# A change to a kernel

A Trainium2 kernel in Tile for eight cores. Each change is traced through the code before it is run; then its result is given, and at the end why.

## The inputs

From the reference program:

~~~python
D_MODEL = 2048
BATCH = 1
SEQ = 1024
DEPTH = 1
GRID_W = 64
CTX_LEN = 256
Q_BLOCK = 128
HEAD_DIM = 128
BRANCH_W = 512
N_BRANCHES = 4
MIX_W = N_BRANCHES * BRANCH_W
A_HEADS = 4
A_KV_HEADS = 2
B_HEADS = 4
NA_KH = 8
NA_KW = 16
C_HEADS = 4
C_KV_HEADS = 2
WINDOW = 128
D_HEADS = 4
MLA_KV_RANK = 512
MLA_NOPE = 128
MLA_ROPE = 64
MLA_V = 128
MLA_QK = MLA_NOPE + MLA_ROPE
ROPE_THETA = 10000.0
EPS = 1e-6
IN_SPLITS = (
    A_HEADS * HEAD_DIM, A_KV_HEADS * HEAD_DIM, A_KV_HEADS * HEAD_DIM, BRANCH_W,
    B_HEADS * HEAD_DIM, B_HEADS * HEAD_DIM, B_HEADS * HEAD_DIM, BRANCH_W,
    C_HEADS * HEAD_DIM, C_KV_HEADS * HEAD_DIM, C_KV_HEADS * HEAD_DIM, BRANCH_W,
    D_HEADS * MLA_QK, MLA_KV_RANK, MLA_ROPE, BRANCH_W,
)
IN_COLS = sum(IN_SPLITS)
kernel_name = 'hybrid_parallel_heads_flow_block'
_drawn_inputs = setup_float32
def setup_float32(seed: int = 0) -> dict:
    key = jax.random.key(0)
    ks = jax.random.split(key, 22)
    f32 = jnp.float32
    def normal(k, shape, scale=1.0):
        return scale * jax.random.normal(k, shape, f32)
    def gain(k, shape):
        return 1.0 + 0.05 * jax.random.normal(k, shape, f32)
    D = D_MODEL
    return {
        'x': normal(ks[0], (BATCH, SEQ, D)),
        'c': normal(ks[1], (BATCH, D)),
        'ctx': normal(ks[2], (BATCH, CTX_LEN, D)),
        'c_ctx': normal(ks[3], (D,)),
        'norm_g': gain(ks[4], (DEPTH, D)),
        'w_ada': normal(ks[5], (DEPTH, D, 3 * D), 0.5 * D ** -0.5),
        'b_ada': normal(ks[6], (DEPTH, 3 * D), 0.01),
        'w_in': normal(ks[7], (DEPTH, D, IN_COLS), D ** -0.5),
        'w_out': normal(ks[8], (DEPTH, MIX_W, D), MIX_W ** -0.5),
        'a_q_g': gain(ks[9], (DEPTH, HEAD_DIM)),
        'a_k_g': gain(ks[10], (DEPTH, HEAD_DIM)),
        'b_q_g': gain(ks[11], (DEPTH, HEAD_DIM)),
        'b_k_g': gain(ks[12], (DEPTH, HEAD_DIM)),
        'b_rpb': normal(ks[13], (DEPTH, B_HEADS, 2 * NA_KH - 1, 2 * NA_KW - 1), 0.1),
        'c_q_g': gain(ks[14], (DEPTH, HEAD_DIM)),
        'c_k_g': gain(ks[15], (DEPTH, HEAD_DIM)),
        'c_sink': normal(ks[16], (DEPTH, C_HEADS), 0.5),
        'd_q_g': gain(ks[17], (DEPTH, MLA_QK)),
        'd_k_g': gain(ks[18], (DEPTH, MLA_QK)),
        'd_kv_g': gain(ks[19], (DEPTH, MLA_KV_RANK)),
        'd_w_uk': normal(ks[20], (DEPTH, MLA_KV_RANK, D_HEADS * MLA_NOPE), MLA_KV_RANK ** -0.5),
        'd_w_uv': normal(ks[21], (DEPTH, MLA_KV_RANK, D_HEADS * MLA_V), MLA_KV_RANK ** -0.5),
    }
def setup_float32(seed=0):
    import zlib
    import numpy as np
    out = dict(_drawn_inputs(seed))
    spreads = {}
    factors = {'ctx': 5.967,
     'norm_g': 8.0,
     'b_ada': 8.0,
     'a_q_g': 8.0,
     'a_k_g': 8.0,
     'b_q_g': 8.0,
     'b_k_g': 8.0,
     'b_rpb': 8.0,
     'c_q_g': 8.0,
     'c_k_g': 8.0,
     'c_sink': 8.0,
     'd_q_g': 8.0,
     'd_k_g': 8.0,
     'd_kv_g': 8.0,
     'd_w_uk': 8.0}
    for name, (base, spread) in spreads.items():
        noise = np.random.default_rng([zlib.crc32(name.encode()), seed]).standard_normal(out[name].shape)
        drawn = base * np.exp(spread * noise) if base else spread * noise
        out[name] = __import__('jax').numpy.asarray(drawn.astype(out[name].dtype))
    for name, factor in factors.items():
        out[name] = (out[name] * factor).astype(out[name].dtype)
    return out
def setup_inputs():
    return {k: jnp.asarray(v).astype(jnp.bfloat16) for k, v in setup_float32(0).items()}
~~~

## The kernel

This version passes the check below. Parts that the changes do not touch are left out, as marked.

~~~python
import ml_dtypes
import numpy as np
from concourse import bass, mybir
from concourse.libnrt import PhysicalAddress, get_dma_mask_from_physical, logical_to_physical_core_id
BF = mybir.dt.bfloat16
FP = mybir.dt.float16
F32 = mybir.dt.float32
ACTF = mybir.ActivationFunctionType
ALU = mybir.AluOpType
AX = mybir.AxisListType
ds = bass.ds
EPS = 1e-6
# ... lines 13 to 15 left out
B_PAIRS = [(j, k) for j in range(4) for k in B_TILES[j]]
# ... lines 17 to 50 left out
        for i, dl in enumerate((-1, 1)):
# ... lines 52 to 55 left out
def kernel(tc, ins, outs):
    nc = tc.nc
    out = outs[0]
    V, S, T, G = nc.vector, nc.scalar, nc.tensor, nc.gpsimd
# ... lines 60 to 63 left out
    hp = (pid // 2) % 2
# ... lines 65 to 85 left out
    with P as P:
        def sb(shape, dt, name):
            return P.tile(shape, dt, name=name)
        mod = sb([128, 8, 8], F32, "mod")
# ... lines 90 to 92 left out
        sac = sb([128, 2, 3, 256], FP, "sac")
        ra = sb([128, 10, 256], FP, "ra")
        rc = sb([128, 7, 256], FP, "rc")
        sbb = sb([128, 5, 256], FP, "sbb")
# ... lines 97 to 101 left out
        epst = sb([128, 1], F32, "epst")
# ... lines 103 to 109 left out
        t2b = sb([128, 6, 128], BF, "t2b")
        snk = sb([128, 1], F32, "snk")
        mbt = sb([128, len(B_PAIRS), 128], BF, "mbt")
        mct = sb([128, 2, 128], BF, "mct")
        W1 = P.tile([128, 16, 512], BF, name="W1", tag="wb")
        def rsqrt(o, ss):
            S.activation(o, ss, ACTF.Sqrt, bias=epst[:, 0:1])
            V.reciprocal(o, o)
        right = tc.sbuf_pool(name="right", bufs=1, side="right")
        RP = right.__enter__()
        W3 = RP.tile([128, 16, 512], BF, name="W3", tag="wa3")
        hT = RP.tile([128, 16, 640], FP, name="hT")
# ... lines 122 to 127 left out
        hS = rt([128, 16, 256], FP, "hS")
        hD = rt([128, 16, 128], FP, "hD")
# ... lines 130 to 147 left out
        ) as cc, tc.manual_schedule(engines=engines):
# ... lines 149 to 177 left out
            with st_pool as SP, tc.psum_pool(name="ps_start", bufs=1) as PS:
# ... lines 179 to 238 left out
                def stats(t):
                    xn = SP.tile([128, 2048], FP, name="xn", bufs=3)
                    xns[t] = xn
                    S.activation(xn[:], xb[t][:], ACTF.Square, scale=2048.0 ** -0.5, accum_out=ssx[:, t:t + 1])
                    rsqrt(rsx[:, t:t + 1], ssx[:, t:t + 1])
                    V.tensor_scalar(xn[:], xb[t][:], rsx[:, t:t + 1], None, ALU.mult)
                def transp(t):
                    xn = xns[t]
                    for hf in range(2):
                        pt = PS.tile([128, 8, 128], FP, name="pt", tag="tr", bufs=3)
                        for k8 in range(8):
                            k = hf * 8 + k8
                            T.transpose(pt[:, k8, :], xn[:, k * 128:(k + 1) * 128], identf[:])
                        V.tensor_copy(hT[:, hf * 8:(hf + 1) * 8, t * 128:(t + 1) * 128], pt[:])
# ... lines 253 to 259 left out
                def gains(which):
                    for c0, c1 in which:
                        pg = PS.tile([128, 512], F32, name="pg", tag="tr", bufs=3)
                        T.matmul(pg[:, 0:c1 - c0], orow[:], row[:, c0:c1], start=True, stop=True)
                        if c0 == 0:
                            V.tensor_scalar(gq[:, 0:384], pg[:, 0:384], 128.0 ** -0.5, None, ALU.mult)
                            V.tensor_scalar(gq[:, 384:512], pg[:, 384:512], 192.0 ** -0.5, None, ALU.mult)
                        elif c0 == 512:
                            V.tensor_scalar(gq[:, 512:576], pg[:, 0:64], 192.0 ** -0.5, None, ALU.mult)
                            V.tensor_copy(grow[:, 576:960], pg[:, 64:448])
                        elif c0 == 960:
                            V.tensor_copy(grow[:, 960:1152], pg[:, 0:192])
                            V.tensor_copy(snk[:], pg[:, 192:193])
                        else:
                            V.tensor_copy(grow[:, c0:c1], pg[:, 0:c1 - c0])
                stats(4)
                transp(4)
                stats(0)
                transp(0)
                gains([(512, 960), (960, 1154)])
                for c4 in range(4):
                    ada(c4)
                smv = sm[:].rearrange("p (kk w) -> p kk w", kk=2)
                for kk in range(2):
                    V.tensor_scalar(smv[:, kk, 0:2], pa[2 + kk][:], b1[:, kk:kk + 1], ct[:, 32 + kk:33 + kk], ALU.add, ALU.mult)
                    last = V.tensor_scalar(smv[:, kk, 2:4], pa[kk][:], ct[:, 34 + kk:35 + kk], None, ALU.add)
                for c2 in range(2):
                    for i, off in enumerate((512, 4096, 768, 4352)):
                        load_w(W3[:, :, i * 128:(i + 1) * 128], j * 128 + off, 128, c2)
                bulk(out=uk[:, :, 0:128], in_=kp(ins["d_w_uk"][0][:, ds(h * 128, 128)]))
                bulk(out=uk[:, :, 128:256], in_=kp(ins["d_w_uv"][0][:, ds(h * 128, 128)]))
                for c2 in range(2):
                    for i, off in enumerate((0, 3584, 1536, 2048)):
                        load_w(W1[:, :, i * 128:(i + 1) * 128], h * 128 + off, 128, c2)
# ... lines 294 to 296 left out
                cc.remote_dma_broadcast_einops(mod[:], sm[:], remote_sem=s_mod, repeat="R p f -> S p R f")
                cc.wait_inc(s_mod, 16, acquire=[mod[:]])
                for i in range(2):
                    o = i * 128
                    G.tensor_tensor(t1k[:, :, o:o + 128], rk[:, :, 0:128], bc(gk[:, o:o + 128], 2), ALU.mult)
                    G.tensor_tensor(t2k[:, :, o:o + 64], rk[:, :, 128:192], bc(gk[:, o + 64:o + 128], 2), ALU.mult)
                    G.tensor_tensor(t2k[:, :, o + 64:o + 128], rk[:, :, 192:256], bc(gk[:, o:o + 64], 2), ALU.mult)
                G.tensor_tensor(t1r[:], rr[:, 0:64], gkd[:, 128:192], ALU.mult)
# ... lines 305 to 310 stand in the diff
                    G.tensor_tensor(t1q[:, :, o:o + 128], rq[:, :, 0:128], bc(gq[:, o:o + 128], 4), ALU.mult)
                    G.tensor_tensor(t2q[:, :, o:o + 64], rq[:, :, 128:192], bc(gq[:, o + 64:o + 128], 4), ALU.mult)
                    G.tensor_tensor(t2q[:, :, o + 64:o + 128], rq[:, :, 192:256], bc(gq[:, o:o + 64], 4), ALU.mult)
                G.tensor_copy(t1q[:, :, 256:512], bc(gq[:, 256:512], 4))
# ... lines 315 to 340 stand in the diff
            flip = rt([128, 128], BF, "flip")
            tall = rt([128, 1152], BF, "tall")
            tall2 = rt([128, 1152], BF, "tall2")
            nc.sync.dma_start(out=mct[:].rearrange("p a b -> p (a b)"), in_=mc_d[ds(u, 1), :, :].rearrange("a p f -> (a p) f"))
            nc.sync.dma_start(out=mbt[:].rearrange("p a b -> p (a b)"), in_=mb_d[ds(u, 1), :, :].rearrange("a p f -> (a p) f"))
            Wg = RP.tile([128, 16, 512], BF, name="Wg", tag="wa3")
            for c2 in range(2):
                for i, off in enumerate((1024, 4608, 6464, 3072)):
                    load_w(Wg[:, :, i * 128:(i + 1) * 128], h * 128 + off, 128, c2)
            mid = tc.sbuf_pool(name="mid", bufs=1)
# ... lines 351 to 355 left out
            sg = sb([128, 4, 512], BF, "sg")
# ... lines 357 to 359 left out
            vd = sb([128, 10, 128], BF, "vd")
            xr = sb([128, 4, 512], BF, "xr")
            for t in range(4):
                nc.sync.dma_start(out=xr[:, t, :], in_=ins["x"][0, ds(u * ((7 - 2 * t) * 128) + t * 128, 128), ds(h * 512, 512)])
            with tc.sbuf_pool(name="work", bufs=2) as WK, tc.psum_pool(name="ps_proj", bufs=1) as PS:
                def acc():
                    return PS.tile([128, 512], F32, name="acc", tag="acc", bufs=6)
                def trp():
                    return PS.tile([128, 1024], FP, name="trp", tag="trp", bufs=2)
                clock = [0.0]
                pending = []
                def tick(w):
                    clock[0] += w
                    while pending and pending[0][0] <= clock[0]:
                        pending.pop(0)[1]()
# ... lines 375 to 377 left out
                def group(items):
                    for c in range(2):
                        for ps, lhs, rhs, n in items:
# ... lines 381 to 394 stand in the diff
                                    ps[:, 0:nh * 128].rearrange("p (a b) -> p a b", b=128),
                                    r[:, 0:nh].unsqueeze(2).broadcast_to([128, nh, 128]), ALU.mult)
                def rope_heads(outap, n, t2, nh, hd):
                    half = hd // 2
                    v = WK.tile([128, 256], FP, name="ropev")
# ... lines 400 to 402 left out
                    V.tensor_tensor(v3[:, :, 0:half], n3[:, :, half:hd], t3[:, :, 0:half], ALU.mult)
                    V.tensor_tensor(v3[:, :, half:hd], n3[:, :, 0:half], t3[:, :, half:hd], ALU.mult)
                    V.tensor_tensor(outap, outap, v[:, 0:nh * hd], ALU.add)
                stages = []
                def lat(i):
                    st = {}
                    def mm():
                        st["ps"], st["pk"] = acc(), acc()
                        lhs = (lambda k: hD[:, k, :]) if i == 0 else (lambda k: hT[:, k, 512:640])
# ... lines 412 to 414 left out
                        return []
                    def vec():
                        ps, pk = st["ps"], st["pk"]
# ... lines 418 to 424 stand in the diff
                        sq2 = WK.tile([128, 64], F32, name="sq2")
                        S.activation(sq2[:], pk[:, 0:64], ACTF.Square, scale=192.0 ** -0.5,
                                     accum_out=sd[:, i, 576:578].bitcast(F32))
                        if i == 0:
                            kr = WK.tile([128, 64], FP, name="kr")
                            S.copy(kr[:], pk[:, 0:64])
                            V.tensor_tensor(sd[:, i, 512:576], kr[:], t1r[:], ALU.mult)
                            rope_heads(sd[:, i, 512:576], kr[:], t2r[:], 1, 64)
                        else:
                            V.tensor_tensor(sd[:, i, 512:576], pk[:, 0:64], gkd[:, 128:192], ALU.mult)
                        V.memset(sd[:, i, 578:580], 0.0)
                    def tr():
                        tp = trp()
                        for k in range(4):
                            T.transpose(tp[:, k * 128:(k + 1) * 128], st["n"][:, k * 128:(k + 1) * 128], identf[:])
                        V.tensor_copy(sd[:, i, 0:512], tp[:, 0:512])
                        if i == 0:
                            def mk_d(r):
                                res = []
                                for x in range(8):
                                    d = r ^ x
                                    if r < 2:
                                        res.append((d, sd_[:], rd_[:, 2 * r:2 * r + 2, :], s_d))
                                    else:
                                        res.append((d, sd_[:, 0, :], rd_[:, r + 2, :], s_d))
                                return res
                            send_arms(mk_d)
                            cc.wait_inc(s_d, 96, acquire=[rd_[:]])
                    return mm, vec, tr
                def kv(i):
                    st = {}
                    def mm():
                        st["ps"] = acc()
                        lhs = (lambda k: hT[:, k, 512:640]) if i == 0 else (lambda k: hS[:, k, (i - 1) * 128:i * 128])
                        return [(st["ps"][:], lhs, lambda k: W3[:, k, :], 512)]
# ... lines 460 to 467 stand in the diff
                        if i == 0:
                            V.tensor_tensor(kk_[:], n[:, 0:256], gk[:, 0:256], ALU.mult)
# ... lines 470 to 476 stand in the diff
                        for b in range(2):
                            T.transpose(tp[:, b * 128:(b + 1) * 128], st["kk"][:, b * 128:(b + 1) * 128], identf[:])
                        V.tensor_copy(sac[:, :, i, 0:128], tp[:, 0:256].rearrange("p (a b) -> p a b", b=128))
                        if i == 2:
                            send_arms(mk_ac)
                            cc.wait_inc(s_ac, 128, acquire=[ra[:], rc[:]])
                    return mm, vec, tr
                def mk_ac(r):
# ... lines 485 to 487 left out
                    for d in order:
                        if hps == 0:
                            res.append((d, sac[:, 0, :, :], ra[:, us * 3:us * 3 + 3, :], s_ac))
                        else:
                            res.append((d, sac[:, 0, 1:3, :], ra[:, 6 + us * 2:8 + us * 2, :], s_ac))
                        if d % 2 == us:
                            if hps == 0:
                                res.append((d, sac[:, 1, :, :], rc[:, 0:3, :], s_ac))
                            else:
                                res.append((d, sac[:, 1, 1:3, :], rc[:, 3:5, :], s_ac))
                        elif hps == 0:
                            res.append((d, sac[:, 1, 0, :], rc[:, 5, :], s_ac))
                        else:
                            res.append((d, sac[:, 1, 2, :], rc[:, 6, :], s_ac))
                    return res
                def q1(t):
                    st = {}
                    def mm():
                        st["ps"] = acc()
                        return [(st["ps"][:], lambda k: hT[:, k, t * 128:(t + 1) * 128], lambda k: W1[:, k, :], 512)]
# ... lines 508 to 515 stand in the diff
                        stt(V, kb[:], ps[:, 384:512], r[:, 3:4], gk[:, 256:384], ALU.mult, ALU.mult)
                        qq = WK.tile([128, 384], FP, name="qq", bufs=4)
                        V.tensor_tensor(qq[:], n[:], t1q[:, t, 0:384], ALU.mult)
                        rope_heads(qq[:, 0:256], n[:, 0:256], t2q[:, t, 0:256], 2, 128)
                        st["qq"], st["kb"] = qq, kb
                    def tr():
                        tp = trp()
                        for b in range(3):
                            T.transpose(tp[:, b * 128:(b + 1) * 128], st["qq"][:, b * 128:(b + 1) * 128], identf[:])
                        T.transpose(tp[:, 384:512], st["kb"][:], identf[:])
                        V.tensor_copy(qT[:, 0:3, t * 128:(t + 1) * 128], tp[:, 0:384].rearrange("p (a b) -> p a b", b=128))
                        S.copy(sbb[:, t, 0:128], tp[:, 384:512])
                    return mm, vec, tr
                def q2(t):
                    st = {}
                    def mm():
                        st["ps"] = acc()
                        return [(st["ps"][:, 0:320], lambda k: hT[:, k, t * 128:(t + 1) * 128], lambda k: W2[:, k, :], 320)]
                    def vec():
                        p2 = st["ps"]
# ... lines 536 to 545 stand in the diff
                        st["qq"] = qq
                    def tr():
                        tp = trp()
                        T.transpose(tp[:, 0:128], st["qq"][:, 0:128], identf[:])
                        T.transpose(tp[0:64, 128:256], st["qq"][:, 128:192], identf[:])
                        V.tensor_copy(qT[:, 3, t * 128:(t + 1) * 128], tp[:, 0:128])
                        S.copy(qTr[:, t * 128:(t + 1) * 128], tp[0:64, 128:256])
                    return mm, vec, tr
                def bctx():
                    st = {}
                    def mm():
                        st["pb"] = acc()
                        group([(st["pb"][:, 0:128], lambda k: hT[:, k, 512:640], lambda k: W1[:, k, 384:512], 128)])
                        group([(st["pb"][:, 128:256], lambda k: hT[:, k, 512:640], lambda k: W2[:, k, 192:320], 128)])
# ... lines 560 to 567 stand in the diff
                        st["kb"] = kb
                    def tr():
# ... lines 570 to 578 stand in the diff
                        nc.gpsimd.dma_start(out=spad[2:17, 48:79], in_=ins["b_rpb"][0, ds(h, 1), :, :].rearrange("a r c -> (a r) c"))
                        nc.gpsimd.dma_start(out=flip[:], in_=flip_d[:, :])
                        nc.gpsimd.dma_start(out=scratch[:, :], in_=spad[:])
                        for qr in range(2):
                            src = bass.AP(tensor=scratch, offset=(1 - qr) * 128, ap=[[1, 64], [128, 18], [1, 64]])
                            nc.gpsimd.dma_start(out=tall[qr * 64:(qr + 1) * 64, :].rearrange("p (a b) -> p a b", b=64), in_=src)
                    return mm, (lambda: None), (lambda: None)
                def gate_ada():
                    st = {}
                    def mm():
                        pg = acc()
                        for i in range(2):
                            for k in range(16):
                                T.matmul(pg[:, i:i + 1], wag[:, k, i * 128:(i + 1) * 128], scT[:, 0, k:k + 1],
                                         start=(k == 0), stop=(k == 15))
                        st["pg"] = pg
                    def vec():
                        V.tensor_tensor(gown[:], st["pg"][:, 0:2], ct[:, 38:40], ALU.add)
                        send_arms(lambda r: [(r, gown[:], gall[:, r % 2, :], s_g), (r ^ 1, gown[:], gall[:, r % 2, :], s_g)])
                        cc.wait_inc(s_g, 32, acquire=[gall[:]])
                    return mm, vec, lambda: None
                def dkv(i):
                    st = {}
                    def mm():
# ... lines 603 to 608 left out
                    def vec():
                        ps = st["ps"]
                        ss = small()
                        sq3 = WK.tile([128, 192], F32, name="sq3")
# ... lines 613 to 629 stand in the diff
                            T.transpose(tp[:, q * 128:(q + 1) * 128], st["kx"][q][:, 0:128], identf[:])
                            T.transpose(tp[0:64, 256 + q * 128:384 + q * 128], st["kx"][q][:, 128:192], identf[:])
                        V.tensor_copy(kd[:, 2 * i:2 * i + 2, :], tp[:, 0:256].rearrange("p (a b) -> p a b", b=128))
                        S.copy(kdr[:, 2 * i:2 * i + 2, :], tp[0:64, 256:512].rearrange("p (a b) -> p a b", b=128))
                    return mm, vec, tr
                def mask_b():
                    def vec():
# ... lines 637 to 648 stand in the diff
                        dg = WK.tile([128, 4, 128], FP, name="dg", bufs=1)
                        for i in range(4):
                            V.tensor_scalar(dg[:, i, :], identf[:], gall[:, i // 2, i % 2:i % 2 + 1], None, ALU.mult)
                        ps = acc()
                        T.matmul(ps[:], ones[:], dg[:].rearrange("p a b -> p (a b)"), start=True, stop=True)
                        S.copy(gtb[:], ps[:])
                    return mm, (lambda: None), (lambda: None)
                def gate_early(i):
                    st = {}
                    def mm():
                        st["ps"] = acc()
                        return [(st["ps"][:], lambda k: Wg[:, k, i * 128:(i + 1) * 128], lambda k: hT[:, k, 0:512], 512)]
                    def vec():
                        th = WK.tile([128, 512], F32, name="thg", bufs=1)
                        S.activation(th[:], st["ps"][:], ACTF.Tanh, scale=0.5)
# ... lines 664 to 680 stand in the diff
        wo = P.tile([128, 16, 512], BF, name="wo", tag="wb")
        for q in range(4):
            nc.sync.dma_start(out=wo[:, q * 4:(q + 1) * 4, :], in_=kp(w_out[q * 512:(q + 1) * 512, ds(h * 512, 512)]))
        late = tc.sbuf_pool(name="late", bufs=1, side="right", reuse_waits="tile")
        LP = late.__enter__()
        ro = LP.tile([128, 4, 4, 4, 128], BF, name="ro")
        rf = LP.tile([128, 2, 4, 4, 512], BF, name="rf")
        with tc.collective(replica_groups=[list(range(8))], shared_outs=[ro[:], rf[:]], sems=9) as cc2, \
# ... lines 689 to 691 left out
            with tc.sbuf_pool(name="attn", bufs=2) as AT, tc.psum_pool(name="ps_attn", bufs=1) as PS:
                def bank(name, tag, dt=F32):
                    return PS.tile([128, 512 if dt is F32 else 1024], dt, name=name, tag=tag, bufs=1)
                nsnk = AT.tile([128, 1], F32, name="nsnk", bufs=1)
                V.tensor_scalar(nsnk[:], snk[:], -1.0, None, ALU.mult)
                own = {0: 1, 1: 2, 2: 3, 3: 4, 4: 6}
                bmap = {0: (sbb, 0), 1: (sbb, 1), 2: (sbb, 2), 3: (sbb, 3), 4: (rb, 1), 5: (rb, 0)}
                tiles_of = {}
                class Unit:
                    def __init__(self, slot, jq):
                        self.slot, self.jq = slot, jq
                        self.br = (0, 1, 3, 2)[slot]
                        q = slice(jq * 128, (jq + 1) * 128)
                        br = self.br
                        if slot == 0:
                            self.n = 1280
                            self.vt = lambda i: ra[:, i, 128:256].bitcast(BF)
                        elif slot == 2:
                            self.n = 1280
                            self.vt = lambda i: vd[:, i, :]
                        else:
                            if slot == 1:
                                self.blocks = [(rc, 0), (rc, 5)] + [(rc, own[kt]) for kt in C_TILES[jq]]
                                self.bias = [None, None] + [None if kt == jq else mct[:, 0 if kt < jq else 1, :] for kt in C_TILES[jq]]
                            else:
                                self.blocks = [(sbb, 4), (rb, 2)] + [bmap[kt] for kt in B_TILES[jq]]
                                self.bias = [None, None] + [mbt[:, B_PAIRS.index((jq, kt)), :] for kt in B_TILES[jq]]
                            self.n = len(self.blocks) * 128
                            self.vt = lambda i: self.blocks[i][0][:, self.blocks[i][1], 128:256].bitcast(BF)
# ... lines 721 to 723 left out
                    def scores(self):
                        jq, br = self.jq, self.br
# ... lines 726 to 729 left out
                        if self.slot in (0, 2):
                            for c0 in range(0, 10, 4):
                                c1 = min(c0 + 4, 10)
# ... lines 733 to 738 left out
                        else:
                            for c0 in range(0, self.nt, 4):
                                c1 = min(c0 + 4, self.nt)
# ... lines 742 to 781 left out
                    def values(self):
                        if self.slot == 0:
                            tiles_of[self.jq] = (bank("pv", "pv"), AT.tile([128, 512], FP, name="o16"), AT.tile([128, 4, 128], BF, name="ot"))
# ... lines 785 to 789 left out
                def gate(i):
                    st = {}
                    def part(a, b):
                        def f():
                            if a == 0:
                                st["ps"] = bank("pg", "po")
                            ps = st["ps"]
                            for k in range(a, b):
                                T.matmul(ps[:], Wg[:, k, i * 128:(i + 1) * 128], hT[:, k, 0:512], start=(k == 0), stop=(k == 15))
                            if b == 16:
                                th = AT.tile([128, 512], F32, name="thg")
                                S.activation(th[:], ps[:], ACTF.Tanh, scale=0.5)
                                stt(V, sg[:, i, :], th[:], 1.0, ps[:], ALU.add, ALU.mult)
                        return f
                    return [part(0, 8), part(8, 16)]
                def ship(jq, s0, s1, sem):
                    def f():
                        _, o16, ot = tiles_of[jq]
# ... lines 808 to 810 left out
                        stt(V, ot[:, s0:s1, :], tp[:, s0 * 128:s1 * 128].rearrange("p (a b) -> p a b", b=128), 0.5,
                            sg[:, s0:s1, jq * 128:(jq + 1) * 128], ALU.mult, ALU.mult)
                        def mk(r):
                            hs = r // 2
                            return [(d, ot[:, s0:s1, :], ro[:, jq, hs, s0:s1, :], sem) for d in (r, r ^ 2, r ^ 4, r ^ 6)]
                        send_arms(mk, cc=cc2)
                        cc2.wait_inc(sem, 48, acquire=[ro[:, jq, :, s0:s1, :]])
                    return f
                def project(t):
                    st = {}
                    def part(a, b):
                        def f():
                            if a == 0:
                                st["po"] = bank("po", "po")
                            po = st["po"]
                            for n in range(a, b):
                                s, hs = n // 4, n % 4
                                T.matmul(po[:], ro[:, t, hs, s, :], wo[:, FEAT[s] + hs, :], start=(n == 0), stop=(n == 15))
                            if b == 16:
                                tf = AT.tile([128, 512], F32, name="tf")
                                of = AT.tile([128, 512], BF, name="of")
                                V.tensor_tensor(tf[:], po[:], gtb[:], ALU.mult)
                                V.tensor_tensor(of[:], tf[:], xr[:, t, :], ALU.add)
                                send_arms(lambda r: [(0, of[:], rf[:, r % 2, t, r // 2, :], s_f[t])],
                                          after=lambda r: cc2.wait_inc(s_f[t], 96, acquire=[rf[:, :, t, :, :]]) if r == 0 else None, cc=cc2)
                                for us in range(2):
                                    gt = t if us == 0 else 7 - t
                                    nc.sync.dma_start(out=out[0, gt * 128:(gt + 1) * 128, :],
                                                      in_=rf[:, us, t, :, :].rearrange("p a b -> p (a b)"), cond=(pid == 0))
                        return f
# ... lines 841 to 846 stand in the diff
                    fill[2 * i - 3][0].append(b)
                for jq in range(3):
                    n = 4 * (jq + 1)
                    fill[n][1].append(ship(jq, 0, 4, s_o[jq]))
# ... lines 851 to 863 stand in the diff
                    if i + 2 < 16:
                        units[i + 2].scores()
                    for f in fill[i][0]:
                        f()
                    un.values()
                    if i + 2 < 16:
                        units[i + 2].softmax()
# ... lines 871 to 876 stand in the diff
        mid.__exit__(None, None, None)
        right.__exit__(None, None, None)
~~~

## The check

Each version is built for the chip and then run in the instruction-level simulator with its race detector on. The run must end, and the outputs must be finite and agree with the reference within bounds. A version can fail by a data race, a semaphore race, a deadlock, NaN or inf, wrong values, a read of memory that it has not written, or a refusal by the build. The simulator fills memory that was never written with NaN and refuses most reads of bytes that still belong to an earlier tile. Tile gives a tile its slot at its first write; tiles of one tag take their slots in the order in which the code first writes them, while other ready work may be reordered; a deadlock over slots is found when the kernel is built.

## Change 1, to the kernel above

~~~diff
--- before.py
+++ after.py
@@ -305,6 +305,26 @@
                 G.tensor_tensor(t2r[:, 0:32], rr[:, 64:96], gkd[:, 160:192], ALU.mult)
                 G.tensor_tensor(t2r[:, 32:64], rr[:, 96:128], gkd[:, 128:160], ALU.mult)
                 stats(1)
+                m = lambda k, w: mod[:, k // 2, (k % 2) * 4 + w:(k % 2) * 4 + w + 1]
+                def modulate(eng, k, c0, c1, a, b):
+                    if eng is S:
+                        S.activation(hT[:, k, c0:c1], hT[:, k, c0:c1], ACTF.Identity, bias=m(k, b), scale=m(k, a))
+                    else:
+                        V.tensor_scalar(hT[:, k, c0:c1], hT[:, k, c0:c1], m(k, a), m(k, b), ALU.mult, ALU.add)
+                stats(2)
+                transp(1)
+                stats(3)
+                transp(2)
+                for k in range(16):
+                    modulate(S if k % 3 == 2 else V, k, 512, 640, 1, 3)
+                transp(3)
+                for k in range(16):
+                    modulate(S if k % 3 == 2 else V, k, 0, 512, 0, 2)
+                    if k % 4 == 3:
+                        k0 = k - 3
+                        V.tensor_copy(hD[:, k0:k0 + 4, :], hT[:, k0:k0 + 4, ds(h * 128, 128)])
+                for c4 in range(4):
+                    G.tensor_copy(hS[:, c4 * 4:(c4 + 1) * 4, :], hT[:, c4 * 4:(c4 + 1) * 4, ds(hp * 256, 256)])
                 gains([(0, 512), (1154, 1666)])
                 for i in range(2):
                     o = i * 128
@@ -315,26 +335,6 @@
                 G.tensor_tensor(t1q[:, :, 512:576], rq[:, :, 256:320], bc(gq[:, 512:576], 4), ALU.mult)
                 G.tensor_tensor(t2q[:, :, 256:288], rq[:, :, 320:352], bc(gq[:, 544:576], 4), ALU.mult)
                 G.tensor_tensor(t2q[:, :, 288:320], rq[:, :, 352:384], bc(gq[:, 512:544], 4), ALU.mult)
-                m = lambda k, w: mod[:, k // 2, (k % 2) * 4 + w:(k % 2) * 4 + w + 1]
-                def modulate(eng, k, c0, c1, a, b):
-                    if eng is S:
-                        S.activation(hT[:, k, c0:c1], hT[:, k, c0:c1], ACTF.Identity, bias=m(k, b), scale=m(k, a))
-                    else:
-                        V.tensor_scalar(hT[:, k, c0:c1], hT[:, k, c0:c1], m(k, a), m(k, b), ALU.mult, ALU.add)
-                transp(1)
-                stats(2)
-                transp(2)
-                stats(3)
-                for k in range(16):
-                    modulate(S if k % 3 == 2 else V, k, 512, 640, 1, 3)
-                transp(3)
-                for k in range(16):
-                    modulate(S if k % 3 == 2 else V, k, 0, 512, 0, 2)
-                    if k % 4 == 3:
-                        k0 = k - 3
-                        V.tensor_copy(hD[:, k0:k0 + 4, :], hT[:, k0:k0 + 4, ds(h * 128, 128)])
-                for c4 in range(4):
-                    G.tensor_copy(hS[:, c4 * 4:(c4 + 1) * 4, :], hT[:, c4 * 4:(c4 + 1) * 4, ds(hp * 256, 256)])
             wag = rt([128, 16, 256], BF, "wag", "wa4")
             bulk(out=wag[:], in_=kp(w_ada[:, ds(pid * 256 + 4096, 256)]))
             spad = rt([24, 128], BF, "spad")
@@ -381,14 +381,19 @@
                             for k in range(c * 8, c * 8 + 8):
                                 mm_(ps, lhs(k), rhs(k), n / 512, start=(k == 0), stop=(k == 15))
                 def small(name="ss"):
-                    return WK.tile([128, 8], F32, name=name, bufs=4)
+                    return WK.tile([128, 8], F32, name=name, bufs=8)
                 def sumsq(ps, n, ss):
                     sq = WK.tile([128, 512], F32, name="sq")
                     S.activation(sq[:, 0:n * 128], ps[:, 0:n * 128], ACTF.Square, scale=128.0 ** -0.5)
+                    yield
                     V.tensor_reduce(ss[:, 0:n], sq[:, 0:n * 128].rearrange("p (a b) -> p a b", b=128), AX.X, ALU.add)
+                    yield
                 def rstd_of(ss, n):
                     r = small("rstd")
-                    rsqrt(r[:, 0:n], ss)
+                    S.activation(r[:, 0:n], ss, ACTF.Sqrt, bias=epst[:, 0:1])
+                    yield
+                    V.reciprocal(r[:, 0:n], r[:, 0:n])
+                    yield
                     return r
                 def scale_heads(n, ps, r, nh):
                     V.tensor_tensor(n[:, 0:nh * 128].rearrange("p (a b) -> p a b", b=128),
@@ -418,7 +423,8 @@
                         sq = WK.tile([128, 512], F32, name="sq")
                         ss = small()
                         S.activation(sq[:], ps[:], ACTF.Square, scale=512.0 ** -0.5, accum_out=ss[:, 0:1])
-                        r = rstd_of(ss[:, 0:1], 1)
+                        yield
+                        r = yield from rstd_of(ss[:, 0:1], 1)
                         n = WK.tile([128, 512], FP, name="n")
                         stt(V, n[:], ps[:], r[:, 0:1], gkv, ALU.mult, ALU.mult)
                         st["n"] = n
@@ -460,8 +466,9 @@
                     def vec():
                         ps = st["ps"]
                         ss = small()
-                        sumsq(ps, 2, ss)
-                        r = rstd_of(ss[:, 0:2], 2)
+                        S.copy(sac[:, :, i, 128:256].bitcast(BF), ps[:, 256:512].rearrange("p (a b) -> p a b", b=128))
+                        yield from sumsq(ps, 2, ss)
+                        r = yield from rstd_of(ss[:, 0:2], 2)
                         n = WK.tile([128, 512], FP, name="n")
                         scale_heads(n, ps, r, 2)
                         kk_ = WK.tile([128, 256], FP, name="kk_", bufs=3)
@@ -470,7 +477,6 @@
                         else:
                             V.tensor_tensor(kk_[:], n[:, 0:256], t1k[:, i - 1, :], ALU.mult)
                             rope_heads(kk_[:], n[:, 0:256], t2k[:, i - 1, :], 2, 128)
-                        S.copy(sac[:, :, i, 128:256].bitcast(BF), ps[:, 256:512].rearrange("p (a b) -> p a b", b=128))
                         st["kk"] = kk_
                     def tr():
                         tp = trp()
@@ -508,8 +514,8 @@
                     def vec():
                         ps = st["ps"]
                         ss = small()
-                        sumsq(ps, 4, ss)
-                        r = rstd_of(ss[:, 0:4], 4)
+                        yield from sumsq(ps, 4, ss)
+                        r = yield from rstd_of(ss[:, 0:4], 4)
                         n = WK.tile([128, 384], FP, name="nq")
                         scale_heads(n, ps, r, 3)
                         kb = WK.tile([128, 128], FP, name="kb", bufs=4)
@@ -536,10 +542,12 @@
                         ss = small()
                         sq3 = WK.tile([128, 192], F32, name="sq3")
                         S.activation(sq3[:], p2[:, 0:192], ACTF.Square, scale=192.0 ** -0.5, accum_out=ss[:, 0:1])
-                        r = rstd_of(ss[:, 0:1], 1)
+                        S.copy(sbb[:, t, 128:256].bitcast(BF), p2[:, 192:320])
+                        yield
+                        r = yield from rstd_of(ss[:, 0:1], 1)
                         n = WK.tile([128, 192], FP, name="nd")
                         S.mul(n[:], p2[:, 0:192], r[:, 0:1])
-                        S.copy(sbb[:, t, 128:256].bitcast(BF), p2[:, 192:320])
+                        yield
                         qq = WK.tile([128, 192], FP, name="qd", bufs=4)
                         V.tensor_tensor(qq[:], n[:], t1q[:, t, 384:576], ALU.mult)
                         rope_heads(qq[:, 128:192], n[:, 128:192], t2q[:, t, 256:320], 1, 64)
@@ -560,8 +568,8 @@
                     def vec():
                         pb = st["pb"]
                         ss = small()
-                        sumsq(pb, 1, ss)
-                        r = rstd_of(ss[:, 0:1], 1)
+                        yield from sumsq(pb, 1, ss)
+                        r = yield from rstd_of(ss[:, 0:1], 1)
                         kb = WK.tile([128, 128], FP, name="kb", bufs=4)
                         stt(V, kb[:], pb[:, 0:128], r[:, 0:1], gk[:, 256:384], ALU.mult, ALU.mult)
                         S.copy(sbb[:, 4, 128:256].bitcast(BF), pb[:, 128:256])
@@ -570,9 +578,12 @@
                         tp = trp()
                         T.transpose(tp[:, 0:128], st["kb"][:], identf[:])
                         V.tensor_copy(sbb[:, 4, 0:128], tp[:, 0:128])
+                    return mm, vec, tr
+                def send_b():
+                    def tr():
                         send_arms(lambda r: [(r ^ 1, sbb[:, 2:5, :], rb[:], s_b)])
                         cc.wait_inc(s_b, 16, acquire=[rb[:]])
-                    return mm, vec, tr
+                    return (lambda: None), (lambda: None), tr
                 def bias_loads():
                     def mm():
                         V.memset(spad[:], 0.0)
@@ -613,17 +624,19 @@
                         for q in range(2):
                             S.activation(sq3[:, 0:128], ps[:, q * 256:q * 256 + 128], ACTF.Square, scale=192.0 ** -0.5,
                                          accum_out=ss[:, q:q + 1])
+                        S.copy(vd[:, 2 * i:2 * i + 2, :], ps[:].rearrange("p (a b) -> p a b", b=256)[:, :, 128:256])
+                        yield
                         ss2 = small("ss2")
                         V.tensor_tensor(ss2[:, 0:2].unsqueeze(2), ss[:, 0:2].unsqueeze(2),
                                         rd[:, 2 * i:2 * i + 2, 576:578].bitcast(F32), ALU.add)
-                        r = rstd_of(ss2[:, 0:2], 2)
+                        yield
+                        r = yield from rstd_of(ss2[:, 0:2], 2)
                         st["kx"] = []
                         for q in range(2):
                             kx = WK.tile([128, 192], FP, name="kx", bufs=10)
                             stt(V, kx[:, 0:128], ps[:, q * 256:q * 256 + 128], r[:, q:q + 1], gkd[:, 0:128], ALU.mult, ALU.mult)
                             V.tensor_scalar(kx[:, 128:192], rd[:, 2 * i + q, 512:576], r[:, q:q + 1], None, ALU.mult)
                             st["kx"].append(kx)
-                        S.copy(vd[:, 2 * i:2 * i + 2, :], ps[:].rearrange("p (a b) -> p a b", b=256)[:, :, 128:256])
                     def tr():
                         tp = trp()
                         for q in range(2):
@@ -637,12 +650,12 @@
                         for c3 in range(3):
                             pt = acc()
                             T.matmul(pt[:, 0:384], flip[:], tall[:, c3 * 384:(c3 + 1) * 384], start=True, stop=True)
-                            V.tensor_copy(tall2[:, c3 * 384:(c3 + 1) * 384], pt[:, 0:384])
+                            S.copy(tall2[:, c3 * 384:(c3 + 1) * 384], pt[:, 0:384])
                         for dl in range(-2, 4):
                             off = (8 + 2 * dl) * 64 - u * (4 * dl * 64) if dl >= 0 else (8 + 2 * dl) * 64 + u * (-4 * dl * 64)
-                            V.tensor_copy(t2b[:, dl + 2, :], tall2[:, ds(off, 128)])
+                            G.tensor_copy(t2b[:, dl + 2, :], tall2[:, ds(off, 128)])
                         for i, (jq, kt) in enumerate(B_PAIRS):
-                            V.tensor_tensor(mbt[:, i, :], mbt[:, i, :], t2b[:, kt - jq + 2, :], ALU.add)
+                            G.tensor_tensor(mbt[:, i, :], mbt[:, i, :], t2b[:, kt - jq + 2, :], ALU.add)
                     return (lambda: None), vec, (lambda: None)
                 def gate_rows():
                     def mm():
@@ -664,17 +677,26 @@
                         stt(V, sg[:, i, :], th[:], 1.0, st["ps"][:], ALU.add, ALU.mult)
                     return mm, vec, None
                 stages = [[lat(1)], [lat(0)], [kv(0), kv(1), kv(2)], [q1(0), q1(1)], [q1(2), q1(3)], [bias_loads()],
-                          [dkv(0), dkv(1), dkv(2)], [gate_ada()], [q2(0), q2(1)], [dkv(3), dkv(4)], [q2(2), q2(3)], [mask_b()],
-                          [gate_rows(), bctx()], [gate_early(0)], [gate_early(1)]]
+                          [dkv(0), dkv(1), dkv(2)], [gate_ada()], [q2(0), q2(1)], [dkv(3), dkv(4)], [bctx()], [q2(2), q2(3)],
+                          [send_b()], [gate_rows()], [mask_b()], [gate_early(1)]]
                 for st in stages:
                     items = []
                     for mm, vec, tr in st:
                         items += mm() or []
                     group(items)
+                    runs = [g for g in (vec() for mm, vec, tr in st) if g is not None]
+                    while runs:
+                        live = []
+                        for g in runs:
+                            try:
+                                next(g)
+                                live.append(g)
+                            except StopIteration:
+                                pass
+                        runs = live
                     for x, (mm, vec, tr) in enumerate(st):
-                        vec()
                         if tr:
-                            pending.append((clock[0] + 15 + 6 * x, tr))
+                            pending.append((clock[0] + 16 + 3 * x, tr))
                 for _, tr in pending:
                     tr()
         inner.__exit__(None, None, None)
@@ -841,6 +863,7 @@
                     return part
                 units = [Unit(slot, jq) for jq in range(4) for slot in range(4)]
                 fill = {i: ([], []) for i in range(17)}
+                ga, gb = gate(0)
                 for i in (2, 3):
                     a, b = gate(i)
                     fill[2 * i - 4][0].append(a)
@@ -851,13 +874,18 @@
                     part = project(jq)
                     fill[n + 2][0].append(part(0, 6))
                     fill[n + 2][1].append(part(6, 10))
-                    fill[n + 3][0].append(part(10, 16))
+                    if jq < 2:
+                        fill[n + 3][0].append(part(10, 16))
+                    else:
+                        rest = part(10, 16)
                 last = project(3)
                 fill[15][0].append(ship(3, 0, 3, s_o[3]))
                 units[0].scores()
                 units[0].softmax()
                 units[1].scores()
                 units[1].softmax()
+                ga()
+                gb()
                 for i, un in enumerate(units):
                     un.transposes()
                     un.denominator()
@@ -871,6 +899,7 @@
                     for f in fill[i][1]:
                         f()
                 ship(3, 3, 4, s_o[4])()
+                rest()
                 last(0, 12)()
                 last(12, 16)()
         late.__exit__(None, None, None)
~~~

### Trace

1. Hunks in order.
 - Start block: `modulate`, `stats(2)`, `transp(1)`, `stats(3)`, `transp(2)`, `transp(3)`, the hT modulation, hD and hS go before `gains([(0, 512), (1154, 1666)])` and the t1q/t2q products. Touches xn (bufs 3), PSUM tag tr (bufs 3), hT, mod.
 - `small` gets 8 buffers; `sumsq` and `rstd_of` become generators.
 - lat, kv, q1, q2, bctx and dkv `vec` become generators; several `S.copy` calls move earlier.
 - The s_b send leaves `bctx.tr` for a new stage `send_b`.
 - `mask_b`: PSUM evacuation to S, t2b and mbt work to G.
 - Stage list: bctx before q2(2), q2(3); `gate_early(0)` dropped; `vec` driven round-robin; tr due at `16 + 3 * x`.
 - Attention: `gate(0)` added before the loop; project(2)'s last part deferred as `rest`.

2. Does the new xn order starve a slot? First writes run xn4, xn0, xn1, xn2, xn3 over three slots. xn2 takes xn4's slot, whose last reader is `transp(4)`, written earlier. xn3 takes xn0's, whose last reader is `transp(0)`, also earlier. Both readers precede the writes in the code, so no instruction waits on a later one.

3. Are mod and hT ready for the moved modulation? `cc.wait_inc(s_mod, 16, acquire=[mod[:]])` stands above all of it. Columns 512:640 come from `transp(4)`. Columns 0:512 are modulated after `transp(3)`, with tiles 0, 1 and 2 transposed before. hD at k=3 copies rows 0:4, already modulated; the last trip k=15 copies 12:16. hS follows all sixteen. The G products of t1q still follow `gains([(0, 512), ...])`, which writes gq[:, 0:512]; gq[:, 512:576] came from the earlier (512, 960) call. Ordering stays sound.

4. Does a generator get dropped, or a caller miss `yield from`? The printed calls in lat, kv, q1, q2, bctx and dkv all use it, and `rstd_of` returns r through it. Plain `vec` functions (gate_ada, mask_b, gate_early, the lambdas) run at the call and return None, which the filter removes. The `while runs` loop drives each generator to StopIteration before tr is queued, so st["kk"], st["qq"], st["kx"] exist when tr runs.

5. Slots under round-robin, worst case kv with three items. WK defaults to two buffers, so sq has two. Round 1 writes sq for kv(0) and kv(1); kv(2)'s Square wants the slot of kv(0). That slot is freed by kv(0)'s `V.tensor_reduce`, written in round 2. Is this a cycle? S stands at kv(2)'s Square; V's reduce of kv(0) needs only kv(0)'s Square, which precedes on S. Nothing printed ahead of it on V needs kv(2)'s Square. V reduces, the slot frees, S continues. First writes of sq stay in code order, so this is a stall, not a cycle.

6. Other tags. n in kv is written and finished inside one segment after the last yield; the two lat n tiles precede it, and their transposes are due 16 ticks after each stage, within the kv group of 3*16 = 48 ticks at the latest, so they are written before kv's `vec`. nd in q2 spans a yield, but two items meet two slots. sq3 in dkv has no reader; only S writes it, in order. ss, rstd and ss2 have eight slots for at most three live. kx needs 5*2 = 10 and has 10. kb's fifth use (bctx) follows the drain of q1(0)'s tr. qd has four for four.

7. PSUM acc has 6 banks plus 2 for trp, eight in all. The largest stage holds three acc; the previous stage's readers are all written before. mask_b takes three single-shot acc tiles, each copied by S. bctx opens its second group in the pb bank only after the first group ends, so no partial sum is cut by the clearing of written bits that the Trainium skill's PSUM page describes.

8. Does send_b ship complete data? It sends sbb[:, 2:5, :]. Key halves 2 and 3 come from q1(2), q1(3) tr; value halves from q2(2), q2(3) `vec`; block 4 from bctx `vec` and tr. The send is queued after the q2(2), q2(3) stage. Timing by the mm_ weights: dkv(3) is due D+16, dkv(4) D+19; bctx's groups add 8, its tr is due D+24; the q2 group adds 20 and ends at D+28, after bctx's tr. pending pops only its head, so send_b cannot overtake bctx or q2. Its group is empty and legal. `cc.wait_inc(s_b, 16, acquire=[rb[:]])` moves with the send; s_b remains with one sender and one wait.

9. mask_b operands. `S.copy(tall2..., pt...)` reads PSUM on ScalarE, allowed. G reads tall2, t2b and mbt, all SBUF; the Trainium skill's PSUM page bars GpSimd from PSUM, and no G operand is PSUM. Offsets: dl=-2 gives 256 + 512u, end at most 896; dl=0 gives 512, end 640; dl=3 gives 896 - 768u, end at most 1024; all within 1152. G already takes a runtime offset in hS. Partitions match between producer and consumer on G, so each Q7 core reads its own 16.

10. Who writes sg[:, 0, :] now? `ga, gb = gate(0)`; `gb()` runs before the loop, with k 0..7 then 8..15 into one po bank and stt into sg[:, 0]. gate(2) next opens po in fill[0], after that stt. The first ship is fill[4][1]. Wg and hT live in RP until `right.__exit__`.

11. `rest`: project(2) opens po at fill[14][0], adds 6:10 at fill[14][1], and now closes after ship(3, 3, 4). No printed line takes tag po between: fill[15][0] holds only ship(3, 0, 3), and `last(0, 12)` follows `rest()`. ship's own bank is on left-out lines 808 to 810; if it shared po, it would wait for ever, but no printed line says so. The jq < 2 parts stay at fill[7] and fill[11]. s_f[2] still precedes s_f[3].

12. Space: three [128, 8] F32 tags grow by 4*32 B, 384 B in all, small.

13. Weighing: no printed line yields a certain fault. The riskiest new access is kv(2)'s sq write in a busy slot, closed by V's reduce of kv(0) depending only on earlier S work; next is the open po across two ships, unresolved only by unseen lines. The expectation is a pass, with a slot deadlock the main alternative.

Verdict before the run: it passes the check (chance of passing: 77 in 100).

### Result

The version passed the check.

## Why change 1 passed

A near version read memory that it had not written, or went out of bounds:

~~~text
concourse.bass_interp.WorkerFailure: Worker process crashed during simulation: 5 (exit code 1), 7 (exit code 1), 8 (exit code 1)
Worker 5 raised RuntimeError: Attempt to read data for sbuf tensor sbb_111 (id: 13) accessed memory that's partially uninitialized
(The other workers' errors are in this exception's `raised`, and on stderr.)
~~~

From that version to this one:

~~~diff
--- before.py
+++ after.py
@@ -579,7 +579,10 @@
                         T.transpose(tp[:, 0:128], st["kb"][:], identf[:])
                         V.tensor_copy(sbb[:, 4, 0:128], tp[:, 0:128])
+                    return mm, vec, tr
+                def send_b():
+                    def tr():
                         send_arms(lambda r: [(r ^ 1, sbb[:, 2:5, :], rb[:], s_b)])
                         cc.wait_inc(s_b, 16, acquire=[rb[:]])
-                    return mm, vec, tr
+                    return (lambda: None), (lambda: None), tr
                 def bias_loads():
                     def mm():
@@ -676,5 +679,5 @@
                 stages = [[lat(1)], [lat(0)], [kv(0), kv(1), kv(2)], [q1(0), q1(1)], [q1(2), q1(3)], [bias_loads()],
                           [dkv(0), dkv(1), dkv(2)], [gate_ada()], [q2(0), q2(1)], [dkv(3), dkv(4)], [bctx()], [q2(2), q2(3)],
-                          [gate_rows()], [mask_b()], [gate_early(1)]]
+                          [send_b()], [gate_rows()], [mask_b()], [gate_early(1)]]
                 for st in stages:
                     items = []
~~~

The place most likely to break is the pair-wise send `(r ^ 1, sbb[:, 2:5, :], rb[:], s_b)`. It reads both halves of blocks 2, 3 and 4. The value halves of blocks 2 and 3 are written only by `S.copy(sbb[:, t, 128:256].bitcast(BF), p2[:, 192:320])` in `q2(2)` and `q2(3)`.

This change moves `[bctx()]` ahead of `[q2(2), q2(3)]`. With the send still inside bctx's `tr`, it is queued before that q2 stage's `vec`, and `tick` pops it on the clock while the q2 matmuls are being written. The near version has exactly that shape, and its run reports `sbb_111` "partially uninitialized": likely those value halves, since the message names the tensor and not the bytes.

Here `[send_b()]` stands after `[q2(2), q2(3)]`. Its `tr` is appended only after that stage's generators have run to the end, and `pending.pop(0)` takes only the head, so bctx's own `tr` is also written first.

The rule comes from the code and the message: the tracker orders a read after the writes already traced, so a send written before its producer reads unwritten memory. `cc.wait_inc(s_b, 16, acquire=[rb[:]])` executes nothing by itself; it makes later uses of `rb` wait.

On a chip. No chip run of this version is shown, and a pass in the simulator leaves that open.

The trace in hindsight. Step 8 decided it: the send is queued after the q2 stage's `vec` and after bctx's `tr`.

Step 6's "within the kv group of 3*16 = 48 ticks at the latest" is not shown to be false, but it rests on `mm_`, whose lines are left out. It matters because kv's `n` and both lat `n` share one tag of two slots, so with both lat `tr` written before kv's `vec` neither slot is held by a reader written later. The three kv `n` tiles themselves fit, since each is written and read inside one segment. Step 8's D+16 to D+28 rest on the same left-out lines; the head-only pop suffices without them.

Step 11's doubt about `ship` sharing the po bank, over left-out lines, is settled by the pass.

To carry over. When stages are reordered and one stage's deferred callback sends a buffer that several stages fill, check that every writer of each sent slice is written in the code before that callback can be popped.
